# Reordering of mixer-phase PSUM jobs (last v projection, block weights, new-pool transposes) and of the first output-projection passes

A Trainium2 kernel in raw Bass, reviewed for correctness before it was run.

## The reference

~~~python
import jax, jax.numpy as jnp
from jax import lax
import numpy as np
D_MODEL = 1024
BATCH = 1
SEQ = 512
DEPTH = 1
DEC_BATCH = 8
DEC_SEQ = 4
PAST_LEN = 4096
PAGE_SIZE = 128
MIX_WIDTH = D_MODEL
POOL_WIDTH = MIX_WIDTH // 2
POOL_WINDOWS = (2, 4, 8, 16)
POOL_GROUPS = len(POOL_WINDOWS)
POOL_GROUP_DIM = POOL_WIDTH // POOL_GROUPS
POOL_BUF = max(POOL_WINDOWS) - 1
SGU_WIDTH = MIX_WIDTH - POOL_WIDTH
SGU_HEADS = 4
SGU_HEAD_DIM = SGU_WIDTH // SGU_HEADS
CHUNK = 128
IN_WIDTH = POOL_WIDTH + 2 * SGU_WIDTH
N_EXPERTS = 32
TOP_K = 4
D_FF = D_MODEL
SWIGLU_LIMIT = 7.0
SWIGLU_ALPHA = 1.702
MOE_BLOCK = 128
PLE_DIM = 256
RMS_EPS = 1e-6
LN_EPS = 1e-5
kernel_name = "hybrid_pool_sgu_moe_decoder_step"
def rmsnorm(x, g):
    xf = x.astype(jnp.float32)
    y = xf * lax.rsqrt(jnp.mean(xf * xf, axis=-1, keepdims=True) + RMS_EPS)
    return (y * g.astype(jnp.float32)).astype(x.dtype)
def head_layernorm(v, g, b):
    vf = v.astype(jnp.float32)
    mu = jnp.mean(vf, axis=-1, keepdims=True)
    var = jnp.mean(jnp.square(vf - mu), axis=-1, keepdims=True)
    y = (vf - mu) * lax.rsqrt(var + LN_EPS) * g.astype(jnp.float32) + b.astype(jnp.float32)
    return y.astype(v.dtype)
def pool_mix(z, prefix, pos0, w_pool, pool_scale):
    B, L, _ = z.shape
    ext = jnp.concatenate([prefix.astype(z.dtype), z], axis=1)
    cs = jnp.cumsum(ext.astype(jnp.float32), axis=1)
    cs = jnp.pad(cs, ((0, 0), (1, 0), (0, 0)))
    pos = pos0 + jnp.arange(L)
    outs = []
    for g, w in enumerate(POOL_WINDOWS):
        cols = slice(g * POOL_GROUP_DIM, (g + 1) * POOL_GROUP_DIM)
        hi = cs[:, POOL_BUF + 1:POOL_BUF + 1 + L, cols]
        lo = cs[:, POOL_BUF + 1 - w:POOL_BUF + 1 - w + L, cols]
        cnt = jnp.minimum(w, pos + 1).astype(jnp.float32)[None, :, None]
        outs.append((hi - lo) / cnt)
    pooled = jnp.stack(outs, axis=2)
    diff = pooled - z.astype(jnp.float32).reshape(B, L, POOL_GROUPS, POOL_GROUP_DIM)
    y = jnp.einsum('blgc,gcd->blgd', diff.astype(z.dtype), w_pool) * pool_scale
    return y.reshape(B, L, POOL_WIDTH), ext[:, -POOL_BUF:]
def sgu_mix(v, w_s, b_s):
    B, L, H, dh = v.shape
    n_chunks = -(-L // CHUNK)
    pad = n_chunks * CHUNK - L
    vp = jnp.pad(v, ((0, 0), (0, pad), (0, 0), (0, 0))).reshape(B, n_chunks, CHUNK, H, dh)
    mask = jnp.tril(jnp.ones((CHUNK, CHUNK), dtype=bool))
    ws = jnp.where(mask[None], w_s, jnp.zeros_like(w_s))
    mixed = jnp.einsum('hij,bcjhd->bcihd', ws, vp) + b_s.T[None, None, :, :, None]
    return mixed.reshape(B, n_chunks * CHUNK, H, dh)[:, :L]
def mixer(h, pool_prefix, pos0, w_in, w_pool, pool_scale, sgu_ln_g, sgu_ln_b, sgu_w, sgu_b, w_out):
    B, L, _ = h.shape
    z = h @ w_in
    z_pool = z[..., :POOL_WIDTH]
    z_uv = jax.nn.gelu(z[..., POOL_WIDTH:], approximate=False)
    u = z_uv[..., :SGU_WIDTH].reshape(B, L, SGU_HEADS, SGU_HEAD_DIM)
    v = z_uv[..., SGU_WIDTH:].reshape(B, L, SGU_HEADS, SGU_HEAD_DIM)
    a_out, pool_buf = pool_mix(z_pool, pool_prefix, pos0, w_pool, pool_scale)
    v = head_layernorm(v, sgu_ln_g, sgu_ln_b)
    b_out = (u * sgu_mix(v, sgu_w, sgu_b)).reshape(B, L, SGU_WIDTH)
    mix = jnp.concatenate([a_out, b_out], axis=-1) @ w_out
    return mix, pool_buf, v.reshape(B, L, SGU_WIDTH)
def moe(h, w_router, b_router, w_up, b_up, w_down, b_down):
    B, L, D = h.shape
    T = B * L
    x = h.reshape(T, D)
    logits = (x @ w_router + b_router).astype(jnp.float32)
    top_logit, top_idx = lax.top_k(logits, TOP_K)
    top_w = jax.nn.softmax(top_logit, axis=-1).astype(x.dtype)
    A = T * TOP_K
    flat_e = top_idx.reshape(-1)
    flat_tok = jnp.arange(A) // TOP_K
    flat_w = top_w.reshape(-1)
    order = jnp.argsort(flat_e)
    sorted_e = flat_e[order]
    counts = jnp.bincount(flat_e, length=N_EXPERTS)
    padded = (counts + MOE_BLOCK - 1) // MOE_BLOCK * MOE_BLOCK
    pad_end = jnp.cumsum(padded)
    pad_start = pad_end - padded
    sort_start = jnp.cumsum(counts) - counts
    dest = pad_start[sorted_e] + (jnp.arange(A) - sort_start[sorted_e])
    n_blocks = -(-A // MOE_BLOCK) + N_EXPERTS
    n_slots = n_blocks * MOE_BLOCK
    slot_tok = jnp.full((n_slots,), T, dtype=jnp.int32).at[dest].set(flat_tok[order].astype(jnp.int32))
    slot_w = jnp.zeros((n_slots,), x.dtype).at[dest].set(flat_w[order])
    block_e = jnp.minimum(jnp.searchsorted(pad_end, jnp.arange(n_blocks) * MOE_BLOCK, side='right'),
                          N_EXPERTS - 1)
    x_pad = jnp.concatenate([x, jnp.zeros((1, D), x.dtype)], axis=0)
    xb = x_pad[slot_tok].reshape(n_blocks, MOE_BLOCK, D)
    def expert_block(args):
        xe, e = args
        gu = xe @ w_up[e] + b_up[e]
        glu = jnp.minimum(gu[:, :D_FF], SWIGLU_LIMIT)
        lin = jnp.clip(gu[:, D_FF:], -SWIGLU_LIMIT, SWIGLU_LIMIT)
        act = glu * jax.nn.sigmoid(SWIGLU_ALPHA * glu) * (lin + 1.0)
        return act @ w_down[e] + b_down[e]
    yb = lax.map(expert_block, (xb, block_e))
    y = jnp.zeros((T + 1, D), x.dtype).at[slot_tok].add(yb.reshape(n_slots, D) * slot_w[:, None])
    return y[:T].reshape(B, L, D)
def layer(x, p, pool_prefix, pos0, norm_mix, w_in, w_pool, pool_scale, sgu_ln_g, sgu_ln_b,
          sgu_w, sgu_b, w_out, norm_ffn, w_router, b_router, w_up, b_up, w_down, b_down,
          w_ple_gate, w_ple_proj):
    mix, pool_buf, v = mixer(rmsnorm(x, norm_mix), pool_prefix, pos0, w_in, w_pool, pool_scale,
                             sgu_ln_g, sgu_ln_b, sgu_w, sgu_b, w_out)
    x = x + mix
    x = x + moe(rmsnorm(x, norm_ffn), w_router, b_router, w_up, b_up, w_down, b_down)
    x = x + jax.nn.sigmoid(x @ w_ple_gate) * (p.astype(x.dtype) @ w_ple_proj)
    return x, pool_buf, v
def setup_inputs(seed: int = 0) -> dict:
    key = jax.random.key(seed)
    ks = jax.random.split(key, 32)
    f32 = jnp.float32
    nrm = lambda k, shape, scale: jax.random.normal(k, shape, f32) * scale
    return {
        "x_prompt": nrm(ks[0], (BATCH, SEQ, D_MODEL), 1.0),
        "x_sample": nrm(ks[1], (DEC_BATCH, DEC_SEQ, D_MODEL), 1.0),
        "state_pool": nrm(ks[2], (DEPTH, DEC_BATCH, POOL_BUF, POOL_WIDTH), 1.0),
        "p_prompt": nrm(ks[3], (DEPTH, BATCH, SEQ, PLE_DIM), 1.0),
        "p_sample": nrm(ks[4], (DEPTH, DEC_BATCH, DEC_SEQ, PLE_DIM), 1.0),
        "norm_mix": 1.0 + nrm(ks[5], (DEPTH, D_MODEL), 0.01),
        "w_in": nrm(ks[6], (DEPTH, D_MODEL, IN_WIDTH), D_MODEL ** -0.5),
        "w_pool": nrm(ks[7], (DEPTH, POOL_GROUPS, POOL_GROUP_DIM, POOL_GROUP_DIM), POOL_GROUP_DIM ** -0.5),
        "pool_scale": 1.0 + nrm(ks[8], (DEPTH, POOL_GROUPS, POOL_GROUP_DIM), 0.1),
        "sgu_ln_g": 1.0 + nrm(ks[9], (DEPTH, SGU_HEADS, SGU_HEAD_DIM), 0.01),
        "sgu_ln_b": nrm(ks[10], (DEPTH, SGU_HEADS, SGU_HEAD_DIM), 0.01),
        "sgu_w": nrm(ks[11], (DEPTH, SGU_HEADS, CHUNK, CHUNK), CHUNK ** -0.5),
        "sgu_b": 1.0 + nrm(ks[12], (DEPTH, SGU_HEADS, CHUNK), 0.1),
        "w_out": nrm(ks[13], (DEPTH, MIX_WIDTH, D_MODEL), MIX_WIDTH ** -0.5),
        "norm_ffn": 1.0 + nrm(ks[14], (DEPTH, D_MODEL), 0.01),
        "w_router": nrm(ks[15], (DEPTH, D_MODEL, N_EXPERTS), D_MODEL ** -0.5),
        "b_router": nrm(ks[16], (DEPTH, N_EXPERTS), 0.01),
        "w_up": nrm(ks[17], (DEPTH, N_EXPERTS, D_MODEL, 2 * D_FF), D_MODEL ** -0.5),
        "b_up": nrm(ks[18], (DEPTH, N_EXPERTS, 2 * D_FF), 0.01),
        "w_down": nrm(ks[19], (DEPTH, N_EXPERTS, D_FF, D_MODEL), D_FF ** -0.5),
        "b_down": nrm(ks[20], (DEPTH, N_EXPERTS, D_MODEL), 0.01),
        "w_ple_gate": nrm(ks[21], (DEPTH, D_MODEL, D_MODEL), D_MODEL ** -0.5),
        "w_ple_proj": nrm(ks[22], (DEPTH, PLE_DIM, D_MODEL), PLE_DIM ** -0.5),
        "norm_final": 1.0 + nrm(ks[23], (D_MODEL,), 0.01),
    }
def reference(x_prompt, x_sample, state_pool, p_prompt, p_sample, norm_mix, w_in, w_pool,
              pool_scale, sgu_ln_g, sgu_ln_b, sgu_w, sgu_b, w_out, norm_ffn, w_router, b_router,
              w_up, b_up, w_down, b_down, w_ple_gate, w_ple_proj, norm_final):
    xp, xs = x_prompt, x_sample
    zero_prefix = jnp.zeros((x_prompt.shape[0], POOL_BUF, POOL_WIDTH), x_prompt.dtype)
    pool_p, pool_s, v_s = [], [], []
    for i in range(DEPTH):
        lw = (norm_mix[i], w_in[i], w_pool[i], pool_scale[i], sgu_ln_g[i], sgu_ln_b[i], sgu_w[i],
              sgu_b[i], w_out[i], norm_ffn[i], w_router[i], b_router[i], w_up[i], b_up[i],
              w_down[i], b_down[i], w_ple_gate[i], w_ple_proj[i])
        xp, bp, _ = layer(xp, p_prompt[i], zero_prefix, 0, *lw)
        xs, bs, vs = layer(xs, p_sample[i], state_pool[i], PAST_LEN, *lw)
        pool_p.append(bp)
        pool_s.append(bs)
        v_s.append(vs)
    y_prompt = rmsnorm(xp, norm_final)
    y_sample = rmsnorm(xs, norm_final)
    new_pool_prompt = jnp.stack(pool_p, axis=0)
    new_pool_sample = jnp.stack(pool_s, axis=0)
    new_sgu_v_sample = jnp.stack(v_s, axis=0)
    return (y_prompt, y_sample, new_pool_prompt, new_pool_sample, new_sgu_v_sample)
_drawn_inputs = setup_inputs
def setup_inputs(seed=0):
    import zlib
    import numpy as np
    out = dict(_drawn_inputs(seed))
    spreads = {}
    factors = {'sgu_ln_g': 19.588,
     'sgu_ln_b': 65.024,
     'b_up': 8.0,
     'b_down': 59.875,
     'norm_final': 194.799,
     'norm_mix': 2.748,
     'norm_ffn': 10.959,
     'b_router': 8.0}
    for name, (base, spread) in spreads.items():
        noise = np.random.default_rng([zlib.crc32(name.encode()), seed]).standard_normal(out[name].shape)
        drawn = base * np.exp(spread * noise) if base else spread * noise
        out[name] = __import__('jax').numpy.asarray(drawn.astype(out[name].dtype))
    for name, factor in factors.items():
        out[name] = (out[name] * factor).astype(out[name].dtype)
    return out
~~~

## The kernel before

This version passed the check below.

Parts that the change does not touch are left out, as marked.

~~~python
from contextlib import ExitStack
import concourse.bass as bass
from concourse import mybir
F32 = mybir.dt.float32
F32R = mybir.dt.float32r
I32 = mybir.dt.int32
U32 = mybir.dt.uint32
ALU = mybir.AluOpType
ACT = mybir.ActivationFunctionType
AX = mybir.AxisListType
P = 128
RING = 6
SPLIT = 3
UP_CHUNKS = 8
DN_CHUNKS = 4
STEP_CHUNKS = UP_CHUNKS + DN_CHUNKS
FIRST_GATHER = 7
NO_ROW = 4096
def build(nc, x_prompt, x_sample, state_pool, p_prompt, p_sample, norm_mix, w_in, w_pool, pool_scale,
          sgu_ln_g, sgu_ln_b, sgu_w, sgu_b, w_out, norm_ffn, w_router, b_router, w_up, b_up, w_down,
          b_down, w_ple_gate, w_ple_proj, norm_final,
          y_prompt, y_sample, new_pool_prompt, new_pool_sample, new_sgu_v):
    SEQ, D = x_prompt.shape[1:]
    DB, DS = x_sample.shape[:2]
    NS = DB * DS
    T = SEQ + NS
    TT = SEQ // P + 1
    LAST = TT - 1
    NT = [P] * LAST + [NS]
    PW = state_pool.shape[3]
    PB = state_pool.shape[2]
    G = PW // P
    LASTG = G - 1
    WINDOWS = (2, 4, 8, 16)
    KD = D // P
    IN = w_in.shape[2]
    SG = (IN - PW) // 2
    E = w_router.shape[2]
    FF = w_down.shape[2]
    TOPK = 4
    PD = w_ple_proj.shape[1]
    KP = PD // P
    OVER = T * TOPK // P - 1
    NBLK = E + OVER + 2
    LEAD = 16
    SB = LEAD + DS
    EXT = LEAD + SEQ + DB * SB
    NORM_EPS, LN_EPS = 1e-6, 1e-5
    LIMIT, ALPHA = 7.0, 1.702
    xn_dram = nc.dram_tensor("xn_rows", [T, D], F32, kind="Internal").ap()
    y4_dram = nc.dram_tensor("expert_rows", [T * TOPK, D], F32, kind="Internal").ap()
# ... lines 52 to 54 left out
    with ctx:
        def sb(name, shape, dt=F32, scope=ctx):
            return scope.enter_context(nc.sbuf_tensor(name, shape, dt))
        def sem(name):
            return ctx.enter_context(nc.semaphore(name))
# ... lines 60 to 241 left out
            sb("unused_picks", [P, P], scope=s)
            over_picks_b = sb("over_picks_b", [P, 2, TT, P], F32R, scope=s)
        with ExitStack() as s:
            ple_rest = sb("ple_rest", [P, TT - 2, D], scope=s)
            sb("unused_rows", [P, 2, D], scope=s)
            yk1 = sb("yk1", [P, TOPK, D], scope=s)
            x2T_hi = sb("x2T_hi", [P, 2, KD, P], F32R, scope=s)
            x2T_lo = sb("x2T_lo", [P, 2, KD, P], F32R, scope=s)
            out_rows = sb("out_rows", [P, 2, D], scope=s)
            gain_f = sb("gain_f", [P, D], scope=s)
            gate_hi = [sb(f"gate_hi{i}", [P, 2, D], F32R, scope=s) for i in range(2)]
            sb("bias_picks", [P, 2, P], scope=s)
            gate_hi += [sb("gate_hi2", [P, 2, D], F32R, scope=s), gate_hi3]
            sq3 = sb("sq3", [P, TT + 1], scope=s)
            part3 = sb("part3", [P, 1], scope=s)
            var3 = sb("var3", [P, TT], scope=s)
            rstd3 = sb("rstd3", [P, TT], scope=s)
        w_z_hi = (w_z_hi0, w_z_hi1)
        w_z_halves = [slice(i * KD // 2, (i + 1) * KD // 2) for i in range(2)]
        HT = T // 2
        assert SEQ > HT
        POOL_STORES = 2 + DB
        YB = 2
        YK = (yk0, yk1)
        ple = [ple0[:], ple1[:]] + [ple_rest[:, t] for t in range(TT - 2)]
        ps = ctx.enter_context(nc.psum_tensor("ps", [P, 8, 512], F32))
        START = [("xT", 0), ("xT", 1), ("v", 0), ("xT", 2), ("v", 1), ("xT", 3), ("v", 2), ("xT", 4), ("misc", 0), ("v", 3),
                 ("blockw", 0), ("v", 4)]
        assert TT == 5
        JOBS = [(name, "A" if name[0] == "v" else "V") for name in START]
        JOBS += [(("z", g), "A") for g in range(G)] + [(("newpool", 0), "A")]
        for g in range(LASTG):
            JOBS += [(("u", g), "A"), (("pool", g), "V"), (("gating", g), "V")]
        JOBS += [(("gating", LASTG), "V"), (("u", LASTG), "A"), (("pool", LASTG), "V")]
        JOB = {name: n for n, (name, _) in enumerate(JOBS)}
        EMPTIED = {}
        for n, (name, who) in enumerate(JOBS):
            EMPTIED[name] = sum(w == who for _, w in JOBS[:n + 1])
        s_job = sem("job_filled")
        s_emptied = {"A": sem("job_emptied_act"), "V": sem("job_emptied_dve")}
        def bank(name, b=0):
            return ps[:, 2 * (JOB[name] % 4) + b, :]
        def banks(name):
            n = 2 * (JOB[name] % 4)
            return ps[:, n:n + 2, :]
        h2_banks = ps[:, 4:6, :]
        logits_bank = ps[:, 6, :]
        rank_bank = ps[:, 7, :]
        count_cols = ps[:, 6, 2 * E:3 * E]
        slot_cols = ps[:, 2, 0:E]
        ple_banks = ps[:, 0:2, :]
        gates_banks = ps[:, 4:6, :]
        def slot(s):
            return (s + 2) % RING
        def w_out_part(k):
            return (1, 2, 3, 3, 4, 4, 5, 5)[k]
        def w_out_hi(k):
            return (w_out_hi0[:], w_out_hi1[:], w_out_hi23[:, 0], w_out_hi23[:, 1])[k] if k < KD // 2 else w_out_hi_b[:, k - KD // 2]
        def w_out_lo(k):
            return (w_out_lo_a, w_out_lo_b)[k // (KD // 2)][:, k % (KD // 2)]
        def mix_low(k):
            return mix_lo[:, k] if k < KD - 1 else mix_lo7[:]
        def out_banks(i):
            n = 2 if i % 2 == 0 else 0
            return ps[:, n:n + 2, :]
        def job_free(pe, name):
            n = JOB[name]
            if n >= 4:
                old, who = JOBS[n - 4]
                pe.wait_ge(s_emptied[who], EMPTIED[old])
        def job_filled(eng, name):
            eng.wait_ge(s_job, JOB[name] + 1)
        ld = {n: sem("ld_" + n) for n in (
            "gain w_v w_v2 w_z w_u small pool_w state sgu ln w_out gain2 router bias ple p gain_f w_out2 w_out3".split())}
# ... lines 316 to 432 left out
        TORD = (LAST, *range(LAST))
        BORD = (0, LAST, *range(1, LAST))
        PLE_BANK = {1: 0, 2: 0, 3: 6, 4: 0}
        BD_BANK = (2, 2, 2, 2, 6)
# ... lines 437 to 451 left out
        def _(sp):
# ... lines 453 to 464 left out
            sp.wait_ge(s_resid0, 1)
            sp.dma_start(resid[0:NS, LAST, :], x_sample.rearrange("b s d -> (b s) d")).then_inc(s_x[LAST], 16)
            load(sgu_w_sb[:], sgu_w[0].rearrange("h i j -> i h j"), "sgu")
            load(state_sb[0:DB * PB, :], state_pool[0].rearrange("b r c -> (b r) c"), "state")
# ... lines 469 to 478 left out
            load(b_router_sb[:], b_router[0].partition_broadcast(P), "router")
            sp.dma_start(new_pool_sample[0, :, 0:PB - DS, :], state_pool[0, :, DS:PB, :]).then_inc(s_pout, 16)
            sp.wait_ge(s_job, JOB[("v", LAST)] + 1)
            for k in range(0, KD, 4):
                load(w_u_sb[:, k:k + 4, :], w_in_v[:, k:k + 4, PW:PW + SG], "w_u")
            w_out_v = w_out.rearrange("a (i k p) n -> p (a i) k n", p=P, k=KD // 2)
            sp.wait_ge(s_job, JOB[("z", G - 1)] + 1)
            load(w_out_a[:], w_out_v[:, 0], "w_out")
            sp.wait_ge(s_job, JOB[("u", G - 1)] + 1)
            load(w_out_b[:, 0:KD // 4, :], w_out_v[:, 1, 0:KD // 4, :], "w_out2")
            load(w_out_b[:, KD // 4:, :], w_out_v[:, 1, KD // 4:, :], "w_out3")
# ... lines 490 to 544 left out
            J = n_over + (E - 1)
# ... lines 546 to 570 left out
            sp.wait_ge(s_out, 16)
            sp.wait_ge(s_pout, 16 * POOL_STORES)
        @block.gpsimd
        def _(pool):
# ... lines 575 to 594 left out
            pool.affine_select(out=same_seq[:], in_=same_seq[:], compare_op=ALU.is_ge, fill=0.0, base=DS - 1,
                               pattern=[[DS, DB], [0, DS]], channel_multiplier=-1).then_inc(s_wpart, 1)
            pool.memset(ext[:, :, 0:LEAD], 0.0).then_inc(s_ext0, 1)
            pool.memset(ext[:, :, LEAD + SEQ:], 0.0).then_inc(s_ext0, 1)
            link(pool.iota(pos_iota[:], pattern=[[1, LEAD]], base=1, channel_multiplier=0,
                           allow_small_or_imprecise_dtypes=True))
# ... lines 601 to 627 left out
            for g in range(G):
                job_emptied = EMPTIED[("z", g)]
                pool.wait_ge(s_emptied["A"], job_emptied)
                pool.wait_ge(s_emptied["V"], EMPTIED[("misc", 0)])
                src = ext[:, g, :]
                if g >= 1:
                    pool.wait_ge(s_diff, g)
                for i in range(g + 1):
# ... lines 636 to 643 left out
                    src = dst
            pool.wait_ge(s_job, JOB[("u", G - 1)] + 1)
            pool.memset(x_rows[:], 0.0).then_inc(s_xzero, 1)
            pool.wait_ge(s_xzero, 1)
# ... lines 648 to 698 left out
        def _(act):
# ... lines 700 to 707 left out
            def x_high(t):
                job_filled(act, ("xT", t))
                act.activation(xTh[:, :, t * P:t * P + NT[t]],
                               banks(("xT", t)).rearrange("p a (b n) -> p (a b) n", n=P)[:, :, 0:NT[t]],
                               ACT.Copy).then_inc(s_xh, 1)
            def w_v_high(i):
                act.wait_ge(ld[("w_v", "w_v2")[i]], 16)
                act.activation(w_v_hi[:, w_z_halves[i], :], w_v_sb[:, w_z_halves[i], :], ACT.Copy).then_inc(s_wvh, 1)
            def v_out(t):
                job_filled(act, ("v", t))
                act.activation(v_sb[0:NT[t], t, :], bank(("v", t))[0:NT[t], :], ACT.Gelu).then_inc(s_emptied["A"], 1)
            square1(0)
            w_v_high(0)
# ... lines 721 to 723 left out
            square1(2)
            x_high(1)
            square1(3)
            x_high(2)
            square1(4)
            v_out(0)
            x_high(3)
            v_out(1)
            x_high(4)
            act.wait_ge(ld["w_z"], 32)
            for i, ks in enumerate(w_z_halves):
                act.activation(w_z_hi[i][:], w_z_sb[:, ks, :], ACT.Copy).then_inc(s_wzh, 1)
            for t in range(2, TT):
                v_out(t)
            act.wait_ge(ld["w_u"], 32)
            act.activation(w_u_hi[:], w_u_sb[:], ACT.Copy).then_inc(s_wuh, 1)
            act.wait_ge(s_ext0, 2)
            act.wait_ge(s_emptied["V"], EMPTIED[("misc", 0)])
            for g in range(G):
                name = ("z", g)
                job_filled(act, name)
                new = bank(name, 1)[:, SEQ - HT:HT]
                act.activation(ext[:, g, LEAD:LEAD + HT], bank(name)[:, 0:HT], ACT.Copy)
                act.activation(ext[:, g, LEAD + HT:LEAD + SEQ], bank(name, 1)[:, 0:SEQ - HT], ACT.Copy)
                act.activation(new_cols[:, g, :], new, ACT.Copy)
                act.activation(ext[:, g, LEAD + SEQ:].rearrange("p (b s) -> p b s", b=DB)[:, :, LEAD:],
                               new.rearrange("p (b s) -> p b s", b=DB), ACT.Copy).then_inc(s_emptied["A"], 1)
            job_filled(act, ("newpool", 0))
            act.activation(pool_rows[0:PB, :], bank(("newpool", 0))[0:PB, :], ACT.Copy).then_inc(s_achain, 1)
            act.activation(pool_rows_s[0:NS, :], bank(("newpool", 0), 1)[0:NS, :], ACT.Copy).then_inc(s_emptied["A"], 1)
            act.wait_ge(s_achain, 1)
            act.dma_start(new_pool_prompt[0, 0], pool_rows[0:PB, :]).then_inc(s_pout, 16)
            act.wait_ge(s_emptied["A"], EMPTIED[("newpool", 0)])
            for b in range(DB):
                act.dma_start(new_pool_sample[0, b, PB - DS:PB, :], pool_rows_s[b * DS:(b + 1) * DS, :]).then_inc(s_pout, 16)
            for g in range(G):
                name = ("u", g)
                if g == LASTG:
                    act.wait_ge(ld["w_out"], 16)
                    act.wait_ge(s_pout, 16 * POOL_STORES)
                    act.activation(w_out_hi0[:], w_out_a[:, 0], ACT.Copy).then_inc(s_woh, 1)
                    act.activation(w_out_hi1[:], w_out_a[:, 1], ACT.Copy).then_inc(s_woh, 1)
                job_filled(act, name)
                act.activation(uT[:, g, :].rearrange("p (b n) -> p b n", b=2), banks(name)[:, :, 0:HT],
                               ACT.Gelu).then_inc(s_emptied["A"], 1)
            act.wait_ge(s_v, TT)
            act.dma_start(new_sgu_v.rearrange("a b s c -> (a b s) c"), v_sb[0:NS, LAST, :]).then_inc(s_out, 16)
            act.activation(w_out_hi23[:], w_out_a[:, 2:4], ACT.Copy).then_inc(s_woh, 1)
            act.wait_ge(s_mix, 2 * G)
            act.wait_ge(s_out, 16)
            for i in range(2):
                act.dma_start(bias_raw[i * E:(i + 1) * E, 0:2 * FF], b_up[0]).then_inc(ld["bias"], 16)
            for i in range(3):
                act.dma_start(bias_raw[i * E:(i + 1) * E, 2 * FF:], b_down[0]).then_inc(ld["bias"], 16)
            for i in range(2):
                act.wait_ge(ld[("w_out2", "w_out3")[i]], 16)
                act.activation(w_out_hi_b[:, 2 * i:2 * i + 2], w_out_b[:, 2 * i:2 * i + 2], ACT.Copy).then_inc(s_woh, 1)
            def square2(t):
                act.wait_ge(s_outd, t + 1)
                act.wait_ge(s_sq, TT + t)
                act.activation(junk2[:], resid[:, t, :], ACT.Square, accum_out=sq2[:, t:t + 1]).then_inc(s_sq, 1)
            def bias_high():
                act.wait_ge(ld["bias"], 80)
                act.activation(bias_hl[0:2 * E, 0:2 * FF], bias_raw[0:2 * E, 0:2 * FF], ACT.Copy)
                act.activation(bias_hl[0:3 * E, 2 * FF:], bias_raw[0:3 * E, 2 * FF:], ACT.Copy).then_inc(s_bias_hi, 1)
            def exponentials(t):
                act.wait_ge(s_top, t + 1)
                act.activation(exps[:, t, :], top8[:, t, 0:TOPK], ACT.Exp, bias=neg_max[:, t:t + 1],
                               accum_out=exp_sum[:, t:t + 1]).then_inc(s_exp, 1)
            bias_high()
            for t in range(TT):
                square2(t)
                if t >= 1:
                    act.wait_ge(s_lgp, t)
                act.wait_ge(s_h2p, t + 1)
                act.activation(h2T[:], h2_banks.rearrange("p a (b n) -> p (a b) n", n=P), ACT.Copy).then_inc(s_h2d, 1)
                if t > 0:
                    exponentials(t - 1)
            act.wait_ge(s_sq, 2 * TT)
            act.wait_ge(s_pTp, 1)
            act.activation(pT[:, :, 0:SEQ], ps[:, 0:KP, :], ACT.Copy).then_inc(s_pTd, 1)
            act.wait_ge(s_pTp, 2)
            act.activation(pT[:, :, SEQ:T], ps[:, 3, 0:KP * NS].rearrange("p (k n) -> p k n", n=NS), ACT.Copy).then_inc(s_pTd, 1)
            def hi_part(J, s):
                wait_landed(act, J, s)
                wait_split_used(act, s_hused, J, s)
                if not (isinstance(J, int) and STEP_CHUNKS * J + s < SPLIT):
                    wait_lo(act, J, s - SPLIT)
                act.activation(w_hi[:, s % SPLIT, :], raw[:, slot(s), :], ACT.Copy).then_inc(s_hi, 1)
            exponentials(LAST)
            for t in range(TT):
# ... lines 815 to 820 left out
            act.wait_ge(s_ple0p, 1)
            act.activation(ple0[:], ple_banks.rearrange("p a n -> p (a n)"), ACT.Copy).then_inc(s_ple0d, 1)
            act.wait_ge(s_gTp, 1)
            act.activation(gatesT[:], gates_banks.rearrange("p a n -> p (a n)")[:, 0:T], ACT.Copy).then_inc(s_gthi, 1)
            def xT_high(u):
                act.wait_ge(s_xtp, u + 1)
                act.activation(xT_hi[:].rearrange("p k n -> p (k n)"), tp, ACT.Copy).then_inc(s_xhi, 1)
            def aT_high(u):
                act.wait_ge(s_atp, u + 1)
                act.activation(aT_hi[:].rearrange("p k n -> p (k n)"), tp, ACT.Copy).then_inc(s_ahi, 1)
            def swish(u):
                act.wait_ge(s_glu, u + 1)
                act.activation(glu[:], glu[:], ACT.Gelu_apprx_sigmoid).then_inc(s_gs, 1)
            def y_out(u, chunks):
                act.wait_ge(s_lused, chunks)
                if not (isinstance(u, int) and u == 0):
                    act.wait_ge(s_scat, 16 * u)
                act.activation(y_rows[:], dn, ACT.Copy).then_inc(s_y, 1)
            def step(J, first=False):
                for x in range(STEP_CHUNKS):
# ... lines 841 to 864 left out
            J = n_over + (E - 1)
            def gate_high(c):
                wait_landed(act, J, STEP_CHUNKS + c)
                act.activation(gate_hi[c][:].rearrange("p j n -> p (j n)"), raw[:, slot(c), :], ACT.Copy).then_inc(s_ghi, 1)
            hi_part(J, UP_CHUNKS)
            hi_part(J, UP_CHUNKS + 1)
# ... lines 871 to 877 left out
            def ple_out(t):
# ... lines 879 to 881 left out
                act.activation(ple[t][0:NT[t]], pair(PLE_BANK[t])[0:NT[t]].rearrange("p a n -> p (a n)"),
                               ACT.Copy).then_inc(s_ple, 1)
            gate_high(0)
            gate_high(1)
# ... lines 886 to 892 left out
            def x2_high(i):
# ... lines 894 to 897 left out
                act.activation(x2T_hi[:, i % 2, :, 0:n],
                               x2_bank(i).rearrange("p a (b n) -> p (a b) n", n=P)[:, :, 0:n], ACT.Copy).then_inc(s_x2h, 1)
            def gate_sigmoid(i):
                if i >= 2:
                    act.wait_ge(s_x3, i - 1)
                if i == 0:
                    act.wait_ge(s_gsum, 1)
                    act.activation(gate[0:NS, 0, :], gate[0:NS, 0, :], ACT.Sigmoid).then_inc(s_gate, 1)
                    return
                act.wait_ge(s_gmm, i + 1)
# ... lines 908 to 915 left out
            act.wait_ge(s_gmm, 1)
            act.activation(gate[0:NS, 0, :], gate_bank(0)[NS:2 * NS].rearrange("p a n -> p (a n)"), ACT.Copy).then_inc(s_glow, 1)
            gate_sigmoid(0)
            for i in range(2, TT):
# ... lines 920 to 936 left out
        def _(pe):
            pe.wait_ge(s_ident, 1)
            def transposes(name, src):
                job_free(pe, name)
                for k in range(KD):
                    mm = pe.transpose(bank(name, k // 4)[:, (k % 4) * P:(k % 4 + 1) * P], src[:, k * P:(k + 1) * P], ident[:])
                mm.then_inc(s_job, 1)
            def project_v(t, i):
                name = ("v", t)
# ... lines 946 to 952 left out
                for k in ks:
                    pe.matmul(bank(name)[0:n, :], xTh[:, k, cols], w_v_hi[:, k, :], start=(k == 0), stop=False)
                pe.wait_ge(s_emptied["V"], EMPTIED[("xT", t)])
                for k in ks:
                    pe.matmul(bank(name)[0:n, :], xTl[:, k, cols], w_v_hi[:, k, :], start=False, stop=False)
# ... lines 958 to 960 left out
                if i == 1:
                    mm.then_inc(s_job, 1)
            def misc():
                name = ("misc", 0)
# ... lines 965 to 972 left out
                pe.transpose(bank(name, 1)[:, G * n:G * n + G], scale4[:], ident[0:G, 0:G])
                pe.transpose(bank(name, 1)[:, G * n + G:G * n + G + KD], gain2_rows[:], ident[0:KD, 0:KD]).then_inc(s_job, 1)
            def block_weights():
                name = ("blockw", 0)
                job_free(pe, name)
                pe.wait_ge(s_chain, 1)
                pe.wait_ge(s_emptied["V"], EMPTIED[("misc", 0)])
                for h in range(G):
                    mm = pe.matmul(bank(name)[0:NS, h * DS:(h + 1) * DS], rep[0:DS, :], wsT[0:DS, h, 0:DS], start=True, stop=True)
                mm.then_inc(s_job, 1)
            for what, t in START:
                if what == "xT":
# ... lines 985 to 990 left out
                        project_v(t, 0)
                    project_v(t, 1)
                elif what == "misc":
                    misc()
                else:
                    block_weights()
            def project(name, w_hi_of, w_lo, g):
                job_free(pe, name)
                cols = slice(g * P, (g + 1) * P)
                for k in range(KD):
                    for b in range(2):
                        half = slice(b * HT, (b + 1) * HT)
                        pe.matmul(bank(name, b)[:, 0:HT], w_hi_of(k)[:, cols], xTh[:, k, half], start=(k == 0), stop=False,
                                  skip_group_check=True)
                        pe.matmul(bank(name, b)[:, 0:HT], w_lo[:, k, cols], xTh[:, k, half], start=False, stop=False,
                                  skip_group_check=True)
                for k in range(KD):
                    for b in range(2):
                        half = slice(b * HT, (b + 1) * HT)
                        mm = pe.matmul(bank(name, b)[:, 0:HT], w_hi_of(k)[:, cols], xTl[:, k, half], start=False,
                                       stop=(k == KD - 1), skip_group_check=True)
                mm.then_inc(s_job, 1)
            pe.wait_ge(s_wzh, 2)
            pe.wait_ge(s_wzl, 2)
            pe.wait_ge(s_emptied["V"], EMPTIED[("xT", LAST)])
            for g in range(G):
                project(("z", g), lambda k: w_z_hi[k // (KD // 2)][:, k % (KD // 2)], w_z_lo, g)
            name = ("newpool", 0)
            job_free(pe, name)
            pe.wait_ge(s_emptied["A"], EMPTIED[("z", G - 1)])
            for g in range(G):
                pe.transpose(bank(name)[0:PB, g * P:(g + 1) * P], ext[:, g, LEAD + SEQ - PB:LEAD + SEQ], ident[:])
            for g in range(G):
                mm = pe.transpose(bank(name, 1)[0:NS, g * P:(g + 1) * P], new_cols[:, g, :], ident[:])
            mm.then_inc(s_job, 1)
            pe.wait_ge(s_wuh, 1)
            pe.wait_ge(s_wul, 1)
            pe.wait_ge(ld["pool_w"], 16)
            def pool_products(g):
                name = ("pool", g)
                job_free(pe, name)
                pe.wait_ge(s_diff, g + 1)
                pe.matmul(bank(name), w_pool_sb[:, g, :], diff[:, 0:SEQ], start=True, stop=True)
                pe.matmul(bank(name, 1)[:, 0:NS], w_pool_sb[:, g, :], diff[:, SEQ:T], start=True, stop=True).then_inc(s_job, 1)
            def gating_products(g):
                name = ("gating", g)
                job_free(pe, name)
                pe.wait_ge(s_v, TT)
                pe.wait_ge(s_emptied["V"], EMPTIED[("blockw", 0)])
                for t in range(LAST):
                    pe.matmul(bank(name)[:, t * P:(t + 1) * P], v_sb[:, t, g * P:(g + 1) * P], wsT[:, g, :], start=True, stop=True)
                pe.matmul(bank(name, 1)[:, 0:NS], v_sb[0:NS, LAST, g * P:(g + 1) * P], block_w[0:NS, g, :],
                          start=True, stop=True).then_inc(s_job, 1)
            for g in range(G):
                project(("u", g), lambda k: w_u_hi[:, k], w_u_lo, g)
                pool_products(g)
                if g < LASTG:
                    gating_products(g)
                if g == LASTG - 1:
                    gating_products(LASTG)
            pe.wait_ge(ld["router"], 32)
            pe.wait_ge(s_const, 11)
            def out_part(i, ks, part):
                n = NT[i]
                first = part == 0 and ks[0] == 0
                last = part == 2 and ks[-1] == KD - 1
                if first:
                    if i == 0:
                        pe.wait_ge(s_emptied["V"], EMPTIED[("gating", G - 2)])
                    elif i == 1:
                        pe.wait_ge(s_emptied["V"], EMPTIED[("pool", LASTG)])
                    else:
                        pe.wait_ge(s_outd, i - 1)
                if i == 0:
                    if part == 0:
                        pe.wait_ge(s_woh, w_out_part(ks[-1]))
                        pe.wait_ge(s_mix, (2 * (G - 1) if ks[-1] < LASTG else 2 * G - 1) if ks[-1] < G else 2 * G)
                    elif part == 1:
                        if ks[-1] < G:
                            pe.wait_ge(s_emptied["V"], EMPTIED[("pool", ks[-1])])
                        else:
                            pe.wait_ge(s_mixlo, G)
                    else:
                        pe.wait_ge(s_wol, w_out_part(ks[-1]))
                for b in range(2):
                    for k in ks:
                        cols = slice(i * P, i * P + n)
                        if part == 1:
                            rows_k = mix_low(k)[:, cols]
                        else:
                            rows_k = ext_hi[:, k, LEAD + i * P:LEAD + i * P + n] if k < G else uT_hi[:, k - G, cols]
                        w = w_out_lo(k) if part == 2 else w_out_hi(k)
                        mm = pe.matmul(out_banks(i)[0:n, b, :], rows_k, w[:, b * 512:(b + 1) * 512], start=(first and k == 0),
# ... lines 1084 to 1088 left out
            def h2_transposes(t):
                pe.wait_ge(s_outd, t + 1)
                if t == 0:
                    pe.wait_ge(s_emptied["V"], EMPTIED[("gating", LASTG)])
                else:
                    pe.wait_ge(s_h2d, t)
                for k in range(KD):
                    mm = pe.transpose(h2_banks[:, k // 4, (k % 4) * P:(k % 4 + 1) * P], resid[:, t, k * P:(k + 1) * P], ident[:])
                mm.then_inc(s_h2p, 1)
            def router(t):
                if t == 0:
                    pe.wait_ge(s_emptied["A"], EMPTIED[("u", LASTG)])
                else:
                    pe.wait_ge(s_lgd, t)
                pe.wait_ge(s_h2d, t + 1)
                pe.wait_ge(s_wr, 1)
                for k in range(KD):
                    mm = pe.matmul(logits_bank[:, 0:E], h2T[:, k, :], w_router_sb[:, k, :], start=(k == 0), stop=(k == KD - 1))
                mm.then_inc(s_lgp, 1)
            def ranks(t):
                n = NT[t]
                if t > 0:
                    pe.wait_ge(s_rkd, t)
                    pe.wait_ge(s_mask, t)
                for i in range(t):
                    pe.matmul(rank_bank[:, 0:E], ones_r[:], mask[:, i, :], start=(i == 0), stop=False)
                pe.wait_ge(s_mask, t + 1)
                pe.matmul(rank_bank[:, 0:E], before_r[0:n, :], mask[0:n, t, :], start=(t == 0), stop=True).then_inc(s_rkp, 1)
            def slots(t):
                if t == 0:
                    pe.wait_ge(s_outd, TT)
                pe.wait_ge(s_picks, t + 1)
                for k in range(TOPK):
                    mm = pe.matmul(slot_cols, picks[:, k, t, :], chosen_row[:, t, k, :], start=(t == 0 and k == 0),
                                   stop=(t == LAST and k == TOPK - 1))
                if t == LAST:
                    mm.then_inc(s_slp, 1)
            halves = (range(0, KD // 2), range(KD // 2, KD))
            for ks in (range(0, 2), range(2, KD // 2)):
                for part in range(3):
                    for i in range(2):
                        out_part(i, ks, part)
            for part in range(3):
                out_part(0, halves[1], part)
            out_part(1, halves[1], 0)
            h2_transposes(0)
            out_part(1, halves[1], 1)
            router(0)
            out_part(1, halves[1], 2)
            for i in range(2, TT):
                out_part(i, halves[0], 0)
                if i == 2:
                    ranks(0)
                out_part(i, halves[0], 1)
                h2_transposes(i - 1)
                out_part(i, halves[0], 2)
                out_part(i, halves[1], 0)
                router(i - 1)
                out_part(i, halves[1], 1)
                out_part(i, halves[1], 2)
                ranks(i - 1)
            pe.wait_ge(ld["p"], 32)
            pe.wait_ge(s_outd, LAST)
            for t in range(LAST):
                for k in range(KP):
                    mm = pe.transpose(ps[:, k, t * P:(t + 1) * P], p_sb[:, t, k * P:(k + 1) * P], ident[:])
            mm.then_inc(s_pTp, 1)
            h2_transposes(LAST)
            for k in range(KP):
                mm = pe.transpose(ps[:, 3, k * NS:(k + 1) * NS], p_sb[0:NS, LAST, k * P:(k + 1) * P], ident[0:NS, 0:NS])
            mm.then_inc(s_pTp, 1)
            for t in range(LAST - 1):
# ... lines 1161 to 1299 left out
            J = n_over + (E - 1)
# ... lines 1301 to 1358 left out
            x2_transposes(1)
            gate_products(0, x2T_hi, NS, 1, "lo", stop=True).then_inc(s_gmm, 1)
            for i in range(1, TT):
                pe.wait_ge(s_x2h, i + 1)
# ... lines 1363 to 1379 left out
        def _(dve):
# ... lines 1381 to 1397 left out
            def x_low(t):
                dve.wait_ge(s_xh, t + 1)
                cols = slice(t * P, t * P + NT[t])
                ins = dve.tensor_tensor(xTl[:, :, cols], banks(("xT", t)).rearrange("p a (b n) -> p (a b) n", n=P)[:, :, 0:NT[t]],
                                        xTh[:, :, cols].bitcast(F32), ALU.subtract)
                ins.then_inc(s_emptied["V"], 1)
            def w_v_low(i):
                dve.wait_ge(s_wvh, i + 1)
# ... lines 1406 to 1417 left out
            def layernorm_stats(t):
                n = NT[t]
                dve.wait_ge(s_emptied["A"], EMPTIED[("v", t)])
                for h in range(G):
                    ins = dve.bn_stats(stats[0:n, h, :], v_sb[0:n, t, h * P:(h + 1) * P])
# ... lines 1423 to 1440 left out
            def pool_out(g):
# ... lines 1442 to 1449 left out
                dve.scalar_tensor_tensor(out=mix_lo[:, g, SEQ:T], in0=bank(name, 1)[:, 0:NS], scalar=scaleT[:, g:g + 1],
                                         in1=ext_hi[:, g, LEAD + SEQ:LEAD + T].bitcast(F32), op0=ALU.mult,
                                         op1=ALU.subtract).then_inc(s_emptied["V"], 1)
            def layernorm_apply(t):
                n = NT[t]
# ... lines 1455 to 1462 left out
            def gating_sum(g):
# ... lines 1464 to 1470 left out
                dve.tensor_tensor(gated[:, SEQ:].rearrange("p (b s) -> p b s", b=DB),
                                  bank(name, 1)[:, 0:NS].rearrange("p (b s) -> p b s", b=DB),
                                  sgu_bias[:, g:g + 1, 0:DS].to_broadcast([P, DB, DS]), ALU.add).then_inc(s_emptied["V"], 1)
                dve.wait_ge(s_emptied["V"], EMPTIED[name])
            def gating_out(g):
                dve.wait_ge(s_emptied["A"], EMPTIED[("u", g)])
                dve.tensor_tensor(gated[:], gated[:], uT[:, g, :], ALU.mult).then_inc(s_gated, 1)
                dve.wait_ge(s_gated, g + 1)
                dve.tensor_copy(uT_hi[:, g, :], gated[:]).then_inc(s_mix, 1)
                dve.wait_ge(s_mix, 2 * g + 2)
                dve.tensor_tensor(mix_low(G + g), gated[:], uT_hi[:, g, :].bitcast(F32), ALU.subtract).then_inc(s_mixlo, 1)
            def w_out_low(part):
                ks = {1: slice(0, 1), 2: slice(1, 2), 3: slice(2, 4), 4: slice(0, 2), 5: slice(2, 4)}[part]
                raw_w, low = ((w_out_a, w_out_lo_a) if part < 4 else (w_out_b, w_out_lo_b))
                high = {1: w_out_hi0[:].rearrange("p (k n) -> p k n", k=1), 2: w_out_hi1[:].rearrange("p (k n) -> p k n", k=1),
                        3: w_out_hi23[:], 4: w_out_hi_b[:, 0:2], 5: w_out_hi_b[:, 2:4]}[part]
                dve.wait_ge(s_woh, part)
                dve.tensor_tensor(low[:, ks], raw_w[:, ks], high.bitcast(F32), ALU.subtract).then_inc(s_wol, 1)
            dve.wait_ge(ld["ln"], 32)
# ... lines 1490 to 1504 left out
            dve.tensor_copy(gain2T[:], bank(name, 1)[:, G * n + G:G * n + G + KD])
            dve.tensor_copy(scaleT[:], bank(name, 1)[:, G * n:G * n + G]).then_inc(s_emptied["V"], 1)
            layernorm_stats(1)
            layernorm_apply(1)
# ... lines 1509 to 1511 left out
            for h in range(G):
                few = bank(name)[0:NS, h * DS:(h + 1) * DS].rearrange("p (o s) -> p o s", o=1).to_broadcast([NS, DB, DS])
                ins = dve.tensor_tensor(block_w[0:NS, h, :].rearrange("p (b s) -> p b s", b=DB), few, same_seq[0:NS], ALU.mult)
            ins.then_inc(s_emptied["V"], 1)
            dve.wait_ge(s_const, 1 + G)
            link(dve.reciprocal(head_fix[:], head_fix[:]))
# ... lines 1518 to 1659 left out
            LINKS = 1
# ... lines 1661 to 1769 left out
            J = n_over + (E - 1)
# ... lines 1771 to 1870 left out
_INS = ["x_prompt", "x_sample", "state_pool", "p_prompt", "p_sample", "norm_mix", "w_in", "w_pool", "pool_scale",
        "sgu_ln_g", "sgu_ln_b", "sgu_w", "sgu_b", "w_out", "norm_ffn", "w_router", "b_router", "w_up", "b_up",
        "w_down", "b_down", "w_ple_gate", "w_ple_proj", "norm_final"]
_OUTS = [(1, 512, 1024), (8, 4, 1024), (1, 1, 15, 512), (1, 8, 15, 512), (1, 8, 4, 512)]
def kernel(**inputs):
# ... lines 1876 to 1881 left out
    for name in _INS:
        a = _np.ascontiguousarray(inputs[name])
        arrays[f"in_{name}_dram"] = a
        args.append(nc.dram_tensor(f"in_{name}_dram", a.shape, _mybir.dt.from_np(a.dtype), kind="ExternalInput").ap())
    for i, shape in enumerate(_OUTS):
        args.append(nc.dram_tensor(f"out_{i}_dram", shape, _mybir.dt.from_np(_np.dtype("float32")), kind="ExternalOutput").ap())
# ... lines 1888 to 1891 left out
~~~

## The change

The change lets the tensor engine do useful work where it used to wait. The last v projection moves ahead of the small block-weight job, and the new-pool transposes move behind the first u projection, so PE no longer waits for ScalarE to empty the last z bank. In the output projection, the three parts of row tile 0 run together before row tile 1, which has to wait for the last pool job. The job tables `JOB` and `EMPTIED` are rebuilt from the new order, so ring slots and counts follow it.

~~~diff
--- before.py
+++ after.py
@@ -265,14 +265,14 @@
         YK = (yk0, yk1)
         ple = [ple0[:], ple1[:]] + [ple_rest[:, t] for t in range(TT - 2)]
         ps = ctx.enter_context(nc.psum_tensor("ps", [P, 8, 512], F32))
         START = [("xT", 0), ("xT", 1), ("v", 0), ("xT", 2), ("v", 1), ("xT", 3), ("v", 2), ("xT", 4), ("misc", 0), ("v", 3),
-                 ("blockw", 0), ("v", 4)]
+                 ("v", 4), ("blockw", 0)]
         assert TT == 5
         JOBS = [(name, "A" if name[0] == "v" else "V") for name in START]
-        JOBS += [(("z", g), "A") for g in range(G)] + [(("newpool", 0), "A")]
+        JOBS += [(("z", g), "A") for g in range(G)]
         for g in range(LASTG):
-            JOBS += [(("u", g), "A"), (("pool", g), "V"), (("gating", g), "V")]
+            JOBS += [(("u", g), "A")] + [(("newpool", 0), "A")] * (g == 0) + [(("pool", g), "V"), (("gating", g), "V")]
         JOBS += [(("gating", LASTG), "V"), (("u", LASTG), "A"), (("pool", LASTG), "V")]
         JOB = {name: n for n, (name, _) in enumerate(JOBS)}
         EMPTIED = {}
         for n, (name, who) in enumerate(JOBS):
@@ -747,16 +747,17 @@
                 act.activation(ext[:, g, LEAD + HT:LEAD + SEQ], bank(name, 1)[:, 0:SEQ - HT], ACT.Copy)
                 act.activation(new_cols[:, g, :], new, ACT.Copy)
                 act.activation(ext[:, g, LEAD + SEQ:].rearrange("p (b s) -> p b s", b=DB)[:, :, LEAD:],
                                new.rearrange("p (b s) -> p b s", b=DB), ACT.Copy).then_inc(s_emptied["A"], 1)
-            job_filled(act, ("newpool", 0))
-            act.activation(pool_rows[0:PB, :], bank(("newpool", 0))[0:PB, :], ACT.Copy).then_inc(s_achain, 1)
-            act.activation(pool_rows_s[0:NS, :], bank(("newpool", 0), 1)[0:NS, :], ACT.Copy).then_inc(s_emptied["A"], 1)
-            act.wait_ge(s_achain, 1)
-            act.dma_start(new_pool_prompt[0, 0], pool_rows[0:PB, :]).then_inc(s_pout, 16)
-            act.wait_ge(s_emptied["A"], EMPTIED[("newpool", 0)])
-            for b in range(DB):
-                act.dma_start(new_pool_sample[0, b, PB - DS:PB, :], pool_rows_s[b * DS:(b + 1) * DS, :]).then_inc(s_pout, 16)
+            def new_pools():
+                job_filled(act, ("newpool", 0))
+                act.activation(pool_rows[0:PB, :], bank(("newpool", 0))[0:PB, :], ACT.Copy).then_inc(s_achain, 1)
+                act.activation(pool_rows_s[0:NS, :], bank(("newpool", 0), 1)[0:NS, :], ACT.Copy).then_inc(s_emptied["A"], 1)
+                act.wait_ge(s_achain, 1)
+                act.dma_start(new_pool_prompt[0, 0], pool_rows[0:PB, :]).then_inc(s_pout, 16)
+                act.wait_ge(s_emptied["A"], EMPTIED[("newpool", 0)])
+                for b in range(DB):
+                    act.dma_start(new_pool_sample[0, b, PB - DS:PB, :], pool_rows_s[b * DS:(b + 1) * DS, :]).then_inc(s_pout, 16)
             for g in range(G):
                 name = ("u", g)
                 if g == LASTG:
                     act.wait_ge(ld["w_out"], 16)
@@ -765,8 +766,10 @@
                     act.activation(w_out_hi1[:], w_out_a[:, 1], ACT.Copy).then_inc(s_woh, 1)
                 job_filled(act, name)
                 act.activation(uT[:, g, :].rearrange("p (b n) -> p b n", b=2), banks(name)[:, :, 0:HT],
                                ACT.Gelu).then_inc(s_emptied["A"], 1)
+                if g == 0:
+                    new_pools()
             act.wait_ge(s_v, TT)
             act.dma_start(new_sgu_v.rearrange("a b s c -> (a b s) c"), v_sb[0:NS, LAST, :]).then_inc(s_out, 16)
             act.activation(w_out_hi23[:], w_out_a[:, 2:4], ACT.Copy).then_inc(s_woh, 1)
             act.wait_ge(s_mix, 2 * G)
@@ -1014,16 +1017,17 @@
             pe.wait_ge(s_wzl, 2)
             pe.wait_ge(s_emptied["V"], EMPTIED[("xT", LAST)])
             for g in range(G):
                 project(("z", g), lambda k: w_z_hi[k // (KD // 2)][:, k % (KD // 2)], w_z_lo, g)
-            name = ("newpool", 0)
-            job_free(pe, name)
-            pe.wait_ge(s_emptied["A"], EMPTIED[("z", G - 1)])
-            for g in range(G):
-                pe.transpose(bank(name)[0:PB, g * P:(g + 1) * P], ext[:, g, LEAD + SEQ - PB:LEAD + SEQ], ident[:])
-            for g in range(G):
-                mm = pe.transpose(bank(name, 1)[0:NS, g * P:(g + 1) * P], new_cols[:, g, :], ident[:])
-            mm.then_inc(s_job, 1)
+            def new_pool_transposes():
+                name = ("newpool", 0)
+                job_free(pe, name)
+                pe.wait_ge(s_emptied["A"], EMPTIED[("z", G - 1)])
+                for g in range(G):
+                    pe.transpose(bank(name)[0:PB, g * P:(g + 1) * P], ext[:, g, LEAD + SEQ - PB:LEAD + SEQ], ident[:])
+                for g in range(G):
+                    mm = pe.transpose(bank(name, 1)[0:NS, g * P:(g + 1) * P], new_cols[:, g, :], ident[:])
+                mm.then_inc(s_job, 1)
             pe.wait_ge(s_wuh, 1)
             pe.wait_ge(s_wul, 1)
             pe.wait_ge(ld["pool_w"], 16)
             def pool_products(g):
@@ -1042,8 +1046,10 @@
                 pe.matmul(bank(name, 1)[:, 0:NS], v_sb[0:NS, LAST, g * P:(g + 1) * P], block_w[0:NS, g, :],
                           start=True, stop=True).then_inc(s_job, 1)
             for g in range(G):
                 project(("u", g), lambda k: w_u_hi[:, k], w_u_lo, g)
+                if g == 0:
+                    new_pool_transposes()
                 pool_products(g)
                 if g < LASTG:
                     gating_products(g)
                 if g == LASTG - 1:
@@ -1124,10 +1130,10 @@
                 if t == LAST:
                     mm.then_inc(s_slp, 1)
             halves = (range(0, KD // 2), range(KD // 2, KD))
             for ks in (range(0, 2), range(2, KD // 2)):
-                for part in range(3):
-                    for i in range(2):
+                for i in range(2):
+                    for part in range(3):
                         out_part(i, ks, part)
             for part in range(3):
                 out_part(0, halves[1], part)
             out_part(1, halves[1], 0)
~~~

## The check

The check is the build for the chip, then a run in the instruction-level simulator with its race detector on. The run must end, and the outputs must be finite and agree with the reference within bounds. The ways it can end:

A. it passes
B. a data race: two accesses to the same memory (SBUF, PSUM or DRAM) that nothing orders, a PSUM bank conflict among them
C. a semaphore race: a wait that different increments can meet, or an increment or clear that is not ordered with a wait and can change what the wait sees
D. deadlock or hang: instructions wait on each other for ever, whether the build finds the cycle, the simulator stops, or the run times out
E. NaN or inf turns up in an output or on the way
F. wrong values: finite, but they differ from the reference by more than the check allows
G. a read of memory that was never written or still holds another tile's data, or an access out of bounds
H. the build refuses the kernel: no space, an operand or instruction that the hardware rules do not allow, or a check of the builder such as low-precision accumulation
I. the chip stops the program with an error

## The review, before the run

**Job ring.** The new numbering is xT0 0, xT1 1, v0 2, xT2 3, v1 4, xT3 5, v2 6, xT4 7, misc 8, v3 9, v4 10, blockw 11, z0–z3 12–15, u0 16, newpool 17, pool0 18, gating0 19, u1 20. From pool0 on, numbers are as before, ending at gating2 25, gating3 26, u3 27, pool3 28.

PE must raise `s_job` in this order, and it does. The START loop follows the list, then come z, `project(("u", 0))`, `new_pool_transposes()` and `pool_products(0)`.

**Emptied counts, A.** v0–v4 give 1–5, z 6–9, u0 10, newpool 11, u1 12. ScalarE now runs the u0 Gelu and then `new_pools()`, the same order. Its own wait `EMPTIED[("newpool", 0)]` is 11, met by its own eleventh increment.

**Emptied counts, V.** xT 1–5, misc 6, blockw 7, pool0 8 are unchanged, so the DVE order still fits.

**Bank reuse through `job_free`:**
- v4 (pair 2) waits for v2, A≥3.
- blockw (pair 3) waits for xT4, V≥5.
- z2 waits for v4, A≥5, and z3 for blockw, V≥7.
- u0 waits for z0 and newpool for z1.
- u1 waits for u0, A≥10, and pool1 for newpool, A≥11.

Each pair waits for its real previous reader. The fixed banks that follow (`out_banks`, `h2_banks`, logits) see the same last jobs as before.

**Deadlock.** v4 needs only x_high(4), x_low(4), the v weights and v2 emptied; none needs blockw. DVE's blockw wait becomes `s_job`≥12, which PE reaches after v4 without needing later DVE work. PE does not wait for u0's evacuation before newpool. No cycle appears.

**new_cols and ext.** The transposes still wait for `EMPTIED[("z", G - 1)]`. `pool_out(0)`, which writes `ext_hi` and `mix_lo`, needs job 18 filled, so it follows newpool even if `ext_hi` shares bytes with `ext`. One new overlap is ScalarE writing `uT[:, 0]` while PE may still be reading `new_cols`. That matters only if those two tensors share addresses, and both belong to the same phase.

**pool_rows.** The old code wrote `uT[:, 0]` with the stores from `pool_rows` still in flight, so the two could not alias. `act.wait_ge(s_pout, 16 * POOL_STORES)` still precedes `w_out_hi0`, and all ten stores are issued before it.

**w_u load, least trusted.** `sp.wait_ge(s_job, JOB[("v", LAST)] + 1)` falls from 12 to 11. It no longer implies that blockw ran or that misc was emptied. It still implies that every v matmul has finished, with the w_v splits and xT4 emptied.

A race would need `w_u_sb` to overlay something that only the old wait protected, such as what blockw or the misc evacuation uses. `wsT` is live until gating. `same_seq` is read by DVE after blockw fills, so the old wait did not protect it either. `rep` is one realistic candidate, and its allocation is not shown.

**w_out loads.** These key on z3 (16, unchanged) and u3 (28, unchanged).

**Output projection.** Only `i == 0` waits for operands. With `i` outermost, tile 0 performs all three parts' waits before tile 1 uses the same operands, so tile 1 is covered.

For ks 0–1 the waits are `s_woh`≥2, `s_mix`≥6, pool1 emptied and `s_wol`≥2. They cover `ext_hi`, `mix_lo[:, 0:2]` and both weight splits. PE raises nothing between the moved calls, so no producer can be starved.

Tile 0 uses banks 2–3, freed by gating2. Tile 1 still waits for pool3 before its first start in banks 0–1. Within each bank the accumulation order is unchanged, so the sums are the same.

**Names and shapes.** Both new functions set or avoid `name` locally, and shapes and dtypes are untouched.

Chances: A 83%, B 8%, C 1%, D 3%, E 1%, F 2%, G 1%, H 1%, I 0%.

Forecast: A

## The result

The version passed the check. It also gave the right result on a Trainium2 chip.

## Which parts matter

Each of these was run through the same check:

- the change without its part at lines 269 to 274 (from `("blockw", 0), ("v", 4)]`) of the kernel before: failed with a data race ("PsumBankConflict: PSUM bank conflict (core 0): PE WRITE(ps) and the earlier Activation READ(ps) both use PSUM bank 0, partitions 0-31, and nothing orders them: the earlier instruction is Activation instruction #39 and engine PE is only synchronized with Activation instructions through #38. Two engines may not access one 2048-byte PSUM bank within the same 32-partition quadrant at the same time, reads included and whether or not their bytes overlap (here partitions 0-14 on Activation and 0-127 on PE): the bank is one single-ported RAM per partition and th")

## Why

**The job table and the PE order move together.** `bank(name)` takes its pair from `JOB[name] % 4`. `job_free` takes the previous user from `JOBS[n - 4]` and its count from `EMPTIED`. The code relies on PE filling jobs, and each reader emptying its own, in list order.

In the new list z0–z3 are jobs 12–15, u0 is 16, newpool 17, pool0 18, gating0 19, u1 20 and pool1 21. PE's loop calls `project(("u", 0), …)`, then `new_pool_transposes()`, then `pool_products(0)`. ScalarE runs the u0 Gelu and then `new_pools()`. So the "A" counts are z 6–9, u0 10, newpool 11, u1 12.

- u1 reuses banks 0–1 and waits for A≥10, the u0 Gelu that read them.
- pool1 reuses banks 2–3 and waits for A≥11. ScalarE raises that on the second newpool copy, behind the first in its queue.

**The run with a part left out.** It kept the old lists and moved only the code. In the old table newpool is job 16 (banks 0–1, A count 10) and u0 is job 17 (banks 2–3, A count 11). ScalarE now emptied u0 first, so the Gelu raised A to 10, which the table read as newpool emptied.

PE's u1, job 20 on banks 0–1, waits through `JOBS[16]` for exactly that 10. It could write bank 0 while ScalarE was still reading `bank(("newpool", 0))[0:PB, :]`.

The message fits: PE writes partitions 0–127 of bank 0, and ScalarE reads partitions 0–14, which are the `PB` = 15 rows. PE is synchronised with ScalarE only through the instruction before that read. The Trainium skill's page "PSUM — Partial Sum Buffer" says that two engines in one bank and quadrant at the same time collide, reads included.

**v4 before blockw.** The START loop follows the list, so this swap renumbers itself. v4 becomes job 10 and waits for v2 (A≥3). blockw becomes 11 and waits for xT4 (V≥5). z2 waits for v4 (A≥5) and z3 for blockw (V≥7). The "V" order xT, misc, blockw is unchanged, so DVE needs no edit. A reader that still took blockw before v4 would not matter here, because ScalarE reads one and DVE the other.

**The w_u load.** `sp.wait_ge(s_job, JOB[("v", LAST)] + 1)` falls from 12 to 11, so the load may start before blockw is filled. The full version passed with the race detector on, so nothing that blockw still needed was overwritten in that run.

**new_cols and pool_rows.** PE's transposes still follow `EMPTIED[("z", G - 1)]`. The u0 Gelu may now write `uT` while `new_cols` is being read, and the `pool_rows` copies now come after that Gelu. The pass shows no conflict. Before `w_out_hi0` is written, `act.wait_ge(s_pout, 16 * POOL_STORES)` still waits for all ten stores; ScalarE issues its nine, from `pool_rows` and `pool_rows_s`, at g = 0, and the tenth is on the SP queue.

**Output projection.** Operand waits sit under `if i == 0:`. With `i` outermost, tile 0 performs the waits of all three parts before tile 1 uses the same operands. Tile 1 still waits for `EMPTIED[("pool", LASTG)]` before its first start. The tiles use separate banks, and each keeps its part order. Running tile 1 first would have put it ahead of those operand waits (not run).

**Not settled.** The START swap, the w_u timing and the projection loop swap were not run apart from the rest. They rest on the code and on the pass of the whole.

## On a chip

The version gave the right result on a Trainium2 chip, so the simulator's pass was borne out in that run. By the Trainium skill's page "PSUM — Partial Sum Buffer" a collision on the chip depends on two accesses meeting in time; the claim that none can meet therefore rests on the waits in the code and the race detector, more than on one good chip run.

## The review in hindsight

The forecast was right. The deciding step was to renumber every job and match three orders: the list, PE's fills ("PE must raise `s_job` in this order, and it does") and ScalarE's empties ("u0 10, newpool 11, u1 12"). From there "u1 waits for u0, A≥10, and pool1 for newpool, A≥11" is the pair of waits that the list edit sets right. In the run without that edit u1's wait fails: the count 10 came from the u0 Gelu while the table gave it to newpool.

The review placed least trust in the earlier w_u load, because the allocation of `rep` could not be seen. The pass of the whole version answers that doubt as far as the race detector sees. The review judged the loop swap safe on the right ground, the waits under `i == 0`.

## What to carry to other kernels

When ring slots and semaphore counts come from a list, moving a job in the code means moving it in the list, and in every engine that fills or empties it if the order of that engine's own jobs changes. After a reorder, recompute each job's number, bank pair and emptied count, and check that the increment which meets each reuse wait comes from the reader of that same bank, at or after its last read. A counting semaphore does not know which job raised it: in the run without the list edit, the count 10 from the u0 Gelu could let PE into a bank that was still being read.
